# A change to a kernel

A Trainium2 kernel in raw Bass. Each change is traced through the code before it is run; then its result is given, and at the end why.

## The inputs

From the reference program:

~~~python
D_MODEL = 1024
BATCH = 1
SEQ = 256
DEPTH = 2
NSA_HEADS = 8
NSA_GROUPS = 2
NSA_HPG = NSA_HEADS // NSA_GROUPS
NSA_DK = 64
NSA_DV = 64
CMP_BLOCK = 32
CMP_STRIDE = 16
SLC_BLOCK = 64
N_SELECT = 16
WINDOW = 512
MLA_HEADS = 8
MLA_NOPE = 64
MLA_ROPE = 32
MLA_V = 64
MLA_Q_RANK = 384
MLA_KV_RANK = 256
ROPE_THETA = 10000.0
D_FF = 2816
N_MOD = 9
Q_BLOCK = 128
NORM_EPS = 1e-6
IN_SPLITS = (
    NSA_HEADS * NSA_DK,
    NSA_GROUPS * NSA_DK,
    NSA_GROUPS * NSA_DV,
    NSA_GROUPS * NSA_DK,
    NSA_GROUPS * NSA_DV,
    NSA_GROUPS * NSA_DK,
    NSA_GROUPS * NSA_DV,
    3 * NSA_HEADS,
    MLA_Q_RANK,
    MLA_KV_RANK,
    MLA_ROPE,
    2 * D_MODEL,
)
IN_TOTAL = sum(IN_SPLITS)
DEPTH_2 = 1
CONV_WIDTH = 512
CONV_K = 3
N_HEADS = 8
HEAD_DIM = 64
ATTN_WIDTH = N_HEADS * HEAD_DIM
N_GROUPS = 4
EXPERTS_PER_GROUP = 8
N_EXPERTS = N_GROUPS * EXPERTS_PER_GROUP
TOP_K_IN_GROUP = 2
D_EXPERT = 256
EPS = 1e-6
_drawn_inputs = setup_inputs
def setup_inputs(seed=0):
    out = dict(first_inputs(seed))
    for name, value in second_inputs(seed + 1).items():
        if name != "x":
            out[name + "_2"] = value
    return out
def setup_inputs(seed=0):
    import zlib
    import numpy as np
    out = dict(_drawn_inputs(seed))
    spreads = {}
    factors = {'cmpk_pe': 4.185,
     'mla_q_norm': 8.0,
     'mla_kv_norm': 8.0,
     'norm1_w_2': 5.949,
     'b_forget_2': 35.576,
     'q_norm_w_2': 56.18,
     'k_norm_w_2': 54.486,
     'norm2_w_2': 26.826,
     'b_router_group_2': 39.31,
     'b_router_expert_2': 52.04}
    for name, (base, spread) in spreads.items():
        noise = np.random.default_rng([zlib.crc32(name.encode()), seed]).standard_normal(out[name].shape)
        drawn = base * np.exp(spread * noise) if base else spread * noise
        out[name] = __import__('jax').numpy.asarray(drawn.astype(out[name].dtype))
    for name, factor in factors.items():
        out[name] = (out[name] * factor).astype(out[name].dtype)
    return out
~~~

## The kernel

This version passes the check below. Parts that the changes do not touch are left out, as marked.

~~~python
import numpy as np
from contextlib import ExitStack
import concourse.bass as bass
from concourse import mybir
F32 = mybir.dt.float32
F32R = mybir.dt.float32r
BF16 = mybir.dt.bfloat16
ALU = mybir.AluOpType
ACT = mybir.ActivationFunctionType
AX = mybir.AxisListType
P = 128
S = 256
T = S // P
D = 1024
KD = D // P
DEPTH = 2
# ... lines 17 to 19 left out
F_UNIT = 256
D_FF = 2816
FFN_UNITS = D_FF // F_UNIT
# ... lines 23 to 31 left out
BLK = 2048
UNIT = 3 * BLK
MIX_IN_UNITS, MERGE_UNITS = 6, 3
LAYER_UNITS = 2 * FFN_UNITS + MIX_IN_UNITS + MERGE_UNITS
HYB_IN_UNITS = 7
HYB_U0 = DEPTH * LAYER_UNITS
MOE_U0 = HYB_U0 + HYB_IN_UNITS + MERGE_UNITS
# ... lines 39 to 44 stand in the diff
C_CQ, C_CKV, C_KR, C_GN, C_KC, C_KS, C_KW, C_Q, C_V = 0, 384, 640, 672, 696, 952, 1080, 1208, 1720
PROJ = C_V
MIX_COLS = 1976
U2_COLS = MIX_COLS - 2 * 768
UQ_OFF = 3520
HYB_QKV = 1536
# ... lines 51 to 58 stand in the diff
SLOPES = [2.0 ** (-8.0 * (h + 1) / HEADS) for h in range(HEADS)]
CHAIN_PER_LAYER = 64
def program(nc, stream, experts, ada, consts, vecs, layer_vecs, cmp_w1, fnorm, x_in, out):
    ctx = ExitStack()
    with ctx:
# ... lines 64 to 71 left out
        uT_hi = sb("uT_hi", [P, KD, S], F32R)
        uT_lo = sb("uT_lo", [P, KD, S], F32R)
        gate_bc = sb("gate_bc", [P, D])
        ada_w = sb("ada_w", [P, 2, KD, ADA_COLS])
        ada_sum = sb("ada_sum", [P, ADA_COLS])
        cst = sb("cst", [P, K_ALL])
        vec = sb("vec", [P, V_ALL])
# ... lines 79 to 110 left out
        ss, ms, sq, rstd = stat[:, 0:2], stat[:, 2:4], stat[:, 4:6], stat[:, 6:8]
# ... lines 112 to 118 left out
        xn, uTf, diag = at(0, T, D), at(2048, KD, S), at(4096, KD, P)
        first_w = [ada_w[:, 0], ada_w[:, 1]] + [at(5120 + i * KD * ADA_COLS, KD, ADA_COLS) for i in range(3)]
        act_g, hid = at(6144, T, F_UNIT), at(6656, T, F_UNIT)
# ... lines 122 to 148 left out
        fn_bc = at(8192, D)
# ... lines 150 to 177 left out
        usf = [at(2048 + i * D, KD, P) for i in range(EXPERT_GROUPS)]
        us_hi = [rat(1024, KD, P), uT_hi[:, :, 0:P], uT_hi[:, :, P:S], rat(1024, KD, P)]
        us_lo = [rat(2048, KD, P), uT_lo[:, :, 0:P], uT_lo[:, :, P:S], rat(2048, KD, P)]
# ... lines 181 to 185 left out
        ACC, GU, HT, MOD = bank[0:4], bank[4:6], bank[6], bank[7]
# ... lines 187 to 198 left out
        x_ready, ss_done, ms_done, sq_done = sem("x_ready"), sem("ss_done"), sem("ms_done"), sem("sq_done")
        rstd_done, xn_done = sem("rstd_done"), sem("xn_done")
# ... lines 201 to 203 left out
        gu0_done, silu_done, h_done = sem("gu0_done"), sem("silu_done"), sem("h_done")
# ... lines 205 to 247 left out
        def gate_place(i, k):
            at_ = 3 * UNIT + BLK + (i * KD + k) * 512
# ... lines 250 to 252 left out
        def expert_place(half, odd, j, order):
# ... lines 254 to 257 left out
            return raw[:, (r - 3) * BLK:(r - 2) * BLK], landed[r - 3], (MOE_U0 + turn_) * 16 + 16
# ... lines 259 to 264 left out
        def _(sp):
            sp.dma_start(cst[:, :], consts).then_inc(cst_landed, 16)
            sp.dma_start(vec[:, :], vecs).then_inc(cst_landed, 16)
            for st in range(ADA_STEPS):
# ... lines 269 to 274 left out
                if st >= ADA_STEPS - 3:
                    j = st - (ADA_STEPS - 3)
                    sp.dma_start(raw[:, j * BLK:(j + 1) * BLK], stream[j]).then_inc(landed[j], 16)
            def load_stream(first, end):
                with sp.Fori(first, end) as i:
                    for r in range(3):
                        sp.wait_ge(split_done, i * 3 + r - 2)
                        sp.dma_start(raw[:, r * BLK:(r + 1) * BLK], stream[i * 3 + r]).then_inc(landed[r], 16)
            def load(half, odd, i, j, at_, order=LAST_BEHIND, again=True):
# ... lines 284 to 291 left out
            def load_rest(half, n, at_):
                with sp.Fori(0, n // 2 - 1) as i:
# ... lines 294 to 303 left out
            sp.wait_ge(mod_step, STAGES * ADA_STEPS + 1)
# ... lines 305 to 311 left out
            with sp.If(sp.value_load(further[0:1, 1:2], min_val=0, max_val=1) > 0):
                load_first(EXPERTS // 2, first_block, True)
                load_rest(EXPERTS // 2, PER_GROUP, first_block)
                sp.wait_ge(x_ready, 2 * (3 * DEPTH + 5))
            sp.wait_ge(x_ready, 2 * (3 * DEPTH + 4))
# ... lines 317 to 319 left out
        def _(pool):
            first_pair = ADA_STEPS // 2
            def load(n, slot):
                pool.dma_start(ada_w[:, slot], ada[n]).then_inc(ada_landed[slot], 16)
            def step(pair, slot, c0, ahead):
# ... lines 325 to 328 left out
                nc.gpsimd.tensor_tensor(w, w, c_act[:, c0:c0 + 8].unsqueeze(2).to_broadcast([P, KD, ADA_COLS]),
# ... lines 330 to 340 left out
            pool.wait_ge(mod_step, ADA_STEPS + 1)
            load(ADA_STEPS, 0)
            load(ADA_STEPS + 1, 1)
            pool.wait_ge(c_ready, 1)
            c2_pair, end_pair = DEPTH * 3 * ADA_STEPS // 2, STAGES * ADA_STEPS // 2
            with pool.Fori(first_pair, c2_pair) as pair:
                for slot in range(2):
                    step(pair, slot, 0, True)
            with pool.Fori(c2_pair, end_pair - 1) as pair:
# ... lines 350 to 354 left out
        def _(act):
            def split(u, js, order=IN_LINE):
                for j in js:
                    r = (order[j] + 3) % 3
                    act.wait_ge(landed[r], (u + (order[j] - r) // 3) * 16 + 16)
                    act.wait_ge(used[j], u + 1)
                    act.activation(w_hi[:, j * BLK:(j + 1) * BLK], raw[:, r * BLK:(r + 1) * BLK], ACT.Copy).then_inc(hi_done, 1)
            def expert_split(half, odd, js, order=LAST_BEHIND):
                for j in js:
# ... lines 364 to 366 left out
                    act.activation(w_hi[:, j * BLK:(j + 1) * BLK], place, ACT.Copy).then_inc(hi_done, 1)
            def rms_squares(q, late=None):
                for t in range(T):
                    act.wait_ge(x_ready, 2 * q + t + 1)
                    act.activation(xn[:, t], x[:, t], ACT.Square, accum_out=ss[:, t:t + 1]).then_inc(ss_done, 1)
                    act.wait_ge(ms_done, 2 * q + t + 1)
                    act.activation(sq[:, t:t + 1], ms[:, t:t + 1], ACT.Sqrt).then_inc(sq_done, 1)
                    if late is not None:
                        split(late, (t,))
            def norm(q, n, late=None):
                rms_squares(q, late)
                act.wait_ge(mod_ready, n + 1)
                for b in range(4):
                    if b % 2 == 0:
                        act.wait_ge(uT_psum, 4 * n + b + 2)
                        for k in (2 * b + 2, 2 * b + 3):
                            e = act.activation(uTf[:, k], ACC[b + 1][:, (k % 2) * S:(k % 2) * S + S], ACT.Identity,
                                               scale=modf[:, 8 + k:9 + k], bias=modf[:, k:k + 1])
                        e.then_inc(uTf_done_a, 1)
                        act.wait_ge(uTf_done_v, 2 * n + b // 2 + 1)
                    else:
                        act.wait_ge(uTf_done_a, 2 * n + b // 2 + 1)
                    act.activation(uT_hi[:, 2 * b:2 * b + 2], uTf[:, 2 * b:2 * b + 2], ACT.Copy).then_inc(uT_hi_done, 1)
                for h, g in enumerate((HT, GU[1])):
                    act.wait_ge(gate_psum, 2 * n + h + 1)
                    act.activation(gate_bc[:, h * 512:(h + 1) * 512], g[:, :], ACT.Copy).then_inc(gate_ready, 1)
            def silu(u, f):
                act.wait_ge(gu0_done, f + 1)
                act.activation(act_g[:, 0], GU[0][:, 0:F_UNIT], ACT.Silu).then_inc(silu_done, 1)
                act.wait_ge(used[1], u + 2)
                act.activation(act_g[:, 1], GU[1][:, 0:F_UNIT], ACT.Silu).then_inc(silu_done, 1)
            def h_split(f):
                act.wait_ge(hT_psum, f + 1)
                act.activation(hT_hi[:, :, :], HT[:, :].rearrange("p (f s) -> p f s", f=2), ACT.Copy).then_inc(hT_hi_done, 1)
            def ffn(u0, f0, n):
                split(u0 + 1, (0,), LAST_BEHIND)
# ... lines 403 to 415 stand in the diff
                split(u0 + 2, (0,))
                for b in range(4):
                    act.wait_ge(yT_psum, 4 * m + b + 1)
# ... lines 419 to 440 left out
            act.activation(c_act[:, :], vec[:, V_C:V_C + 16], ACT.Silu).then_inc(c_ready, 1)
            for j in range(2):
                act.wait_ge(landed[j], 16)
# ... lines 444 to 450 stand in the diff
                ffn(l * LAYER_UNITS, l * 2 * FFN_UNITS, FFN_UNITS)
                norm(l * 3 + 1, l * 3 + 1)
                split(u_mix, (2,))
# ... lines 454 to 517 left out
                    act.wait_ge(oT_psum, l * 4 + b + 1)
                    act.activation(oT_hi[b // 2][:, 2 * (b % 2):2 * (b % 2) + 2], bank[3 + b][:, :].rearrange("p (c s) -> p c s", c=2),
                                   ACT.Copy).then_inc(oT_hi_done, 1)
                merge(u_mix + MIX_IN_UNITS, l)
# ... lines 522 to 528 stand in the diff
            u = HYB_U0
            split(u, (2,))
            for m in range(HYB_IN_UNITS):
                if m + 1 < HYB_IN_UNITS:
# ... lines 533 to 567 left out
            for b in range(2):
                act.wait_ge(kh_psum, b + 1)
                act.activation(kT_h[:, 2 * b:2 * b + 2], bank[2 + 2 * b][:, :].rearrange("p (c s) -> p c s", c=2), ACT.Copy,
                               scale=vec[:, V_KN:V_KN + 1]).then_inc(kh_ready, 1)
# ... lines 572 to 579 left out
            norm(q6 + 2, n6 + 1)
# ... lines 581 to 595 left out
            def picks_out(n, tiles):
# ... lines 597 to 602 left out
                act.activation(sparse_w[:, 0:tiles], GU[1][:, 64:64 + tiles * PER_GROUP].rearrange("p (i e) -> p i e", i=tiles),
# ... lines 604 to 607 left out
            def sparse_unit(half, odd, first=False, last=False):
                if not first:
                    sparse_h_split(half * 2 + (MOE_F0 + odd - 1))
                if not last:
                    expert_split(*after(half, odd), (0,))
                act.wait_ge(used[1], half * 2 + (MOE_U0 + odd + 2))
                act.activation(act_g[:, 0], GU[0][:, 0:F_UNIT], ACT.Silu).then_inc(silu_done, 2)
                if not last:
                    expert_split(*after(half, odd), (1,))
                expert_split(half, odd, (2,), IN_LINE if last else LAST_BEHIND)
# ... lines 618 to 622 left out
            def expert_group(n, beside, first=False, last=False):
# ... lines 624 to 628 left out
                with act.Fori(0, halves - 1) as i:
                    sparse_unit(i + half, 1)
                    sparse_unit(i + (half + 1), 0)
                sparse_unit(half + halves - 1, 1, last=last)
                if last:
# ... lines 634 to 655 left out
        def _(dve):
            V = nc.vector
            links = [0, 0]
            def link(ins, layer=None):
                links[0] += 1
                ins.then_inc(chain, 1)
                dve.wait_ge(chain, links[1] + links[0])
            def split(u, js, order=IN_LINE):
                for j in js:
                    b, r = slice(j * BLK, (j + 1) * BLK), (order[j] + 3) % 3
                    dve.wait_ge(hi_done, u * 3 + order[j] + 1)
                    V.tensor_tensor(w_lo[:, b], raw[:, r * BLK:(r + 1) * BLK], f32(w_hi[:, b]), ALU.subtract).then_inc(split_done, 1)
            def expert_split(half, odd, js, order=LAST_BEHIND):
                for j in js:
                    b, place = slice(j * BLK, (j + 1) * BLK), expert_place(half, odd, j, order)[0]
                    dve.wait_ge(hi_done, (half * 2 + (MOE_U0 + odd)) * 3 + (order[j] + 1))
                    V.tensor_tensor(w_lo[:, b], place, f32(w_hi[:, b]), ALU.subtract).then_inc(split_done, 1)
            def rms(q, t):
                c = slice(t, t + 1)
                dve.wait_ge(ss_done, 2 * q + t + 1)
                V.tensor_scalar(ms[:, c], ss[:, c], 1.0 / D, EPS, ALU.mult, ALU.add).then_inc(ms_done, 1)
                dve.wait_ge(sq_done, 2 * q + t + 1)
                V.reciprocal(rstd[:, c], sq[:, c]).then_inc(rstd_done, 1)
                dve.wait_ge(rstd_done, 2 * q + t + 1)
            def modulation(n, gain=None, half=1.0):
                dve.wait_ge(mod_step, n * ADA_STEPS + ADA_STEPS + 1)
                link(V.tensor_tensor(modf[:, :], MOD[:, 0:24], vec[:, bass.ds(V_BADA + n * 24, 24)], ALU.add))
                e = V.tensor_scalar(modf[:, 8:16], modf[:, 8:16], 1.0, None, ALU.add)
                if gain is not None:
                    link(e)
                    e = V.tensor_tensor(modf[:, 8:16], modf[:, 8:16], gain, ALU.mult)
                e.then_inc(mod_ready, 1)
                for k in range(KD):
                    d = V.tensor_scalar(diag[:, k], ident, modf[:, 16 + k:17 + k], half, ALU.mult, ALU.mult)
                d.then_inc(diag_done, 1)
                dve.wait_ge(mod_ready, n + 1)
            def norm_tile(q, t):
                rms(q, t)
                V.tensor_scalar(xn[:, t], x[:, t], rstd[:, t:t + 1], None, ALU.mult).then_inc(xn_done, 1)
            def norm(q, n, tiles=range(T), late=None):
                for t in tiles:
                    norm_tile(q, t)
                for b in (0, 2):
                    dve.wait_ge(uT_psum, 4 * n + b + 1)
                    for k in (2 * b, 2 * b + 1):
                        e = V.tensor_scalar(uTf[:, k], ACC[b][:, (k % 2) * S:(k % 2) * S + S], modf[:, 8 + k:9 + k], modf[:, k:k + 1],
                                            ALU.mult, ALU.add)
                    e.then_inc(uTf_done_v, 1)
                for b in range(4):
                    dve.wait_ge(uT_hi_done, 4 * n + b + 1)
                    V.tensor_tensor(uT_lo[:, 2 * b:2 * b + 2], uTf[:, 2 * b:2 * b + 2], f32(uT_hi[:, 2 * b:2 * b + 2]),
# ... lines 707 to 721 stand in the diff
                                ALU.subtract).then_inc(hT_ready, 1)
            def x_update(n, done, banks=ACC, between=lambda: None):
                for t in range(T):
                    if t == 0:
                        dve.wait_ge(first_tile, n + 1)
                    else:
                        between()
                        dve.wait_ge(*done)
                    for h in range(2):
                        m = V.tensor_tensor(upd[:, t, h], banks[2 * t + h][:, :], gate_bc[:, h * 512:(h + 1) * 512], ALU.mult)
# ... lines 732 to 750 stand in the diff
                for t in range(T):
                    dve.wait_ge(pa_psum, 2 * m + t + 1)
                    for h in range(2):
                        e = V.tensor_tensor(y[:, t, h * 512:(h + 1) * 512], gates[h][:, t], ACC[2 * t + h][:, :], ALU.mult)
# ... lines 755 to 769 left out
                following()
                split(u0 + 2, (2,))
                def rest():
                    between()
                    if more:
                        split(u0 + 3, (0,))
                x_update(stage, (used[1], u0 + 4), between=rest)
# ... lines 777 to 835 left out
            for j in range(2):
                b = slice(j * BLK, (j + 1) * BLK)
                dve.wait_ge(hi_done, j + 1)
                V.tensor_tensor(w_lo[:, b], raw[:, b], f32(w_hi[:, b]), ALU.subtract).then_inc(split_done, 1)
# ... lines 840 to 850 stand in the diff
                split(u_mix, (2,))
                split(u_mix + 1, (0, 1))
                dve.wait_ge(w_done, l * 7 + 1)
# ... lines 854 to 966 left out
                    V.tensor_tensor(oT_lo[b // 2][:, 2 * (b % 2):2 * (b % 2) + 2], bank[3 + b][:, :].rearrange("p (c s) -> p c s", c=2),
                                    f32(oT_hi[b // 2][:, 2 * (b % 2):2 * (b % 2) + 2]), ALU.subtract).then_inc(oT_ready, 1)
                dve.wait_ge(w_evac_a, l * 9 + 9)
# ... lines 970 to 986 stand in the diff
            split(u, (2,))
            for m in range(HYB_IN_UNITS):
                if m + 1 < HYB_IN_UNITS:
# ... lines 990 to 1006 left out
            V.tensor_scalar(qk_gain[:, 0:1], vec[:, V_QN:V_QN + 1], DH ** -0.5, None, ALU.mult)
            V.tensor_scalar(qk_ss, qk_ss, 1.0 / DH, EPS, ALU.mult, ALU.add).then_inc(qkn_ms, 1)
            dve.wait_ge(w_evac_a, DEPTH * 9 + 9)
            bf = vec[:, V_BF:V_BF + 8].unsqueeze(1).to_broadcast([P, T, 8])
# ... lines 1011 to 1031 left out
            for j in range(3):
                for c in range(4):
                    w = vec[:, V_CONV + 3 * c + j:V_CONV + 3 * c + j + 1]
# ... lines 1035 to 1057 left out
            merge(um, DEPTH, n6, gate_sets_h, lambda: modulation(n6 + 1, gain=vec[:, V_N2:V_N2 + 8]),
                  lambda: norm_tile(q6 + 2, 0), more=False)
            norm(q6 + 2, n6 + 1, (1,))
            def gathered(n, i):
                dve.wait_ge(us_psum, 2 * n + 2)
                for k in range(4, KD):
# ... lines 1064 to 1073 left out
            br = vec[:, V_BR:V_BR + 36].unsqueeze(1).to_broadcast([P, T, 36])
# ... lines 1075 to 1098 left out
            V.tensor_copy(g_total, GU[1][:, 0:4])
            link(V.tensor_tensor(g_cum[:, :, :], GU[1][:, 4:12].rearrange("p (t g) -> p t g", t=T), g_sel[:, :, :], ALU.mult))
# ... lines 1101 to 1128 left out
            def sparse_unit(half, odd, i, e, first=False, last=False):
                if not first:
                    sparse_h_split(half * 2 + (MOE_F0 + odd - 1))
                if not last:
                    expert_split(*after(half, odd), (0,))
                dve.wait_ge(silu_done, (half * 2 + (MOE_F0 + odd)) * 2 + 2)
                V.scalar_tensor_tensor(hid[:, 0], act_g[:, 0], sparse_w[:, i, bass.ds(e, 1)], GU[0][:, F_UNIT:2 * F_UNIT],
                                       ALU.mult, ALU.mult).then_inc(h_done, 2)
                if not last:
                    expert_split(*after(half, odd), (1,))
                expert_split(half, odd, (2,), IN_LINE if last else LAST_BEHIND)
            def expert_group(n, i, beside, first=False, last=False):
# ... lines 1141 to 1143 left out
                with dve.Fori(0, halves - 1) as e:
                    sparse_unit(e + half, 1, i, e * 2 + 1)
                    sparse_unit(e + (half + 1), 0, i, e * 2 + 2)
                sparse_unit(half + halves - 1, 1, i, PER_GROUP - 1, last=last)
                if last:
# ... lines 1149 to 1160 left out
            x_update(n6 + 1, (spread_done, 1), SPREAD)
            with dve.If(dve.value_load(further[0:1, 1:2], min_val=0, max_val=1) > 0):
# ... lines 1163 to 1172 left out
                x_update(n6 + 2, (spread_done, 2), SPREAD)
        @block.tensor
        def _(pe):
# ... lines 1176 to 1179 left out
            def need(u, seen, off, n, order=IN_LINE):
                for j in range(off // BLK, (off + n - 1) // BLK + 1):
                    if j not in seen:
                        pe.wait_ge(split_done, u * 3 + order[j] + 1)
                        seen.add(j)
            def mm3(dst, xh, xl, off, n, first, last):
                pe.matmul(dst, xh, w_hi[:, off:off + n], start=first, stop=False, skip_group_check=True)
                pe.matmul(dst, xh, w_lo[:, off:off + n], start=False, stop=False, skip_group_check=True)
                return pe.matmul(dst, xl, w_hi[:, off:off + n], start=False, stop=last, skip_group_check=True)
            def tok(t):
                return slice(t * P, (t + 1) * P)
            def ada_step(n, col, first=None):
                if first is not None:
                    pe.wait_ge(mod_ready, first)
                pe.wait_ge(ada_ready, n - ADA_STEPS + 1)
                for h in range(2):
                    m = pe.matmul(MOD[:, bass.ds(col + h, 1)], ada_sum[:, h * P:(h + 1) * P], ones[:, 0:1],
                                  start=True, stop=True, skip_group_check=True)
                m.then_inc(mod_step, 1)
            def columns(u, ncol, b0, ada_n=None, ada_c=0, stage=None, off0=0, close=(0, 1, 2), first_of=None):
                seen, n2 = set(), ncol - 512
                m = None
                for k in range(KD):
                    off = off0 + k * ncol
                    need(u, seen, off, ncol)
                    if first_of is not None and k % 2 == 0:
                        pe.wait_ge(uT_ready, 4 * first_of + k // 2 + 1)
                    for t in range(T):
                        m = mm3(bank[b0 + t][:, 0:min(512, ncol)], uT_hi[:, k, tok(t)], uT_lo[:, k, tok(t)], off, min(512, ncol),
                                k == 0, k == KD - 1)
                        if n2 > 0:
                            dst = bank[b0 + 2][:, t * n2:(t + 1) * n2]
                            m = mm3(dst, uT_hi[:, k, tok(t)], uT_lo[:, k, tok(t)], off + 512, n2, k == 0 and t == 0, k == KD - 1)
                    for j in close:
                        if k < KD - 1 and off < (j + 1) * BLK <= off + ncol:
                            m.then_inc(used[j], 1)
                    if ada_n is not None and k == 3:
                        ada_step(ada_n, ada_c, stage)
                m.then_inc(w_done, 1)
                for j in close:
                    if (j + 1) * BLK > off0 + (KD - 1) * ncol:
                        release(used[j])
                if ada_n is not None:
                    ada_step(ada_n + 1, ada_c + 2)
# ... lines 1224 to 1230 stand in the diff
                        if t == T - 1:
                            m.then_inc(uT_psum, 1)
# ... lines 1233 to 1242 stand in the diff
                    if first_of is not None and t == 1 and k == 0:
                        pe.wait_ge(gate_ready, 2 * first_of + 2)
                    m = mm3(GU[t][:, :], uT_hi[:, k, tok(t)], uT_lo[:, k, tok(t)], k * 512, 512, k == 0, k == KD - 1)
                    if k == KD - 1 and t == 0:
                        m.then_inc(gu0_done, 1)
                    if t == T - 1 and k in (3, 7):
                        m.then_inc(used[k // 4], 1)
            def turn(f):
                pe.wait_ge(h_done, f * 2 + 2)
                for t in range(T):
                    for c in range(2):
                        m = pe.transpose(HT[:, c * S + t * P:c * S + (t + 1) * P], hid[:, t, c * P:(c + 1) * P], ident)
# ... lines 1255 to 1261 stand in the diff
                                False, last and c == 1)
                    if last and (t, c) == (0, 1):
# ... lines 1264 to 1281 stand in the diff
                seen = {}
                for t in range(T):
                    pe.wait_ge(*ready[t])
                    for k, (u, off) in enumerate(chunks):
                        need(u, seen.setdefault(str(u), set()), off, D)
# ... lines 1287 to 1291 left out
            def merge(u0, m, close2):
# ... lines 1293 to 1305 left out
                for half in range(2):
                    for t in range(T):
                        for k in range(4 * half, 4 * half + 4):
                            u, off = (u1, BLK + k * D) if k < 4 else (u2, (k - 4) * D)
                            need(u, seen.setdefault(str(u), set()), off, D)
# ... lines 1311 to 1314 left out
                            for h in range(2):
                                e = mm3(ACC[2 * t + h][:, :], yT_hi[:, k, tok(t)], yT_lo[:, k, tok(t)], off + h * 512, 512, k == 0, k == KD - 1)
                            if (t, k) == (0, KD - 1):
                                e.then_inc(first_tile, 1)
                            elif t == T - 1 and k % 2 == 1:
                                e.then_inc(used[off // BLK], 1)
# ... lines 1321 to 1343 left out
            def pv_job(j0, jobs, j, v_copied):
                kind, qt, g = jobs[j]
                pe.wait_ge(pt_copied_a, j0 + j + 1)
                if v_copied is not None:
# ... lines 1348 to 1381 left out
            def turn_rows(dst, src, cols, parts=P):
                for t in range(T):
                    m = pe.transpose(dst[0:parts, t * P:(t + 1) * P], src(t, cols), ident)
# ... lines 1385 to 1390 left out
            for st in range(ADA_STEPS):
                slot = st % len(first_w)
                pe.wait_ge(first_landed[slot], 16 * (st // len(first_w)) + 16)
                for h in range(2):
                    for k in range(KD):
                        m = pe.matmul(MOD[:, 2 * st + h:2 * st + h + 1], first_w[slot][:, k, h * P:(h + 1) * P], c_act[:, k:k + 1],
                                      start=k == 0, stop=k == KD - 1, skip_group_check=True)
                m.then_inc(mod_step, 1)
            with pe.Fori(0, DEPTH) as l:
                u_mix = l * LAYER_UNITS + FFN_UNITS
                norm(l * 3, l * 3)
                ffn(l * LAYER_UNITS, l * 2 * FFN_UNITS, FFN_UNITS, l * 3, l * 3 + 1)
                norm(l * 3 + 1, l * 3 + 1)
                stage = l * 3 + 2
                for m in range(2):
                    if m == 1:
                        pe.wait_ge(gate_ready, l * 6 + 4)
                    columns(u_mix + m, 768, 3 * m, stage * ADA_STEPS + 2 * m, 4 * m, stage if m == 0 else None,
                            first_of=l * 3 + 1 if m == 0 else None)
                pe.wait_ge(w_evac_a, l * 9 + 2)
                pe.wait_ge(w_evac_v, l * 3 + 1)
                columns(u_mix + 2, U2_COLS, 0, stage * ADA_STEPS + 4, 8, close=(0,))
                src = lambda t, cols: proj[:, t, cols]
# ... lines 1414 to 1474 left out
                seen = set()
                for b in range(4):
                    for k in range(3):
                        off = UQ_OFF + k * 768 + (b % 2) * 384
                        need(u_mix + 2, seen, off, 384)
# ... lines 1480 to 1487 left out
                need(u_mix + 3, set(), 0, BLK)
# ... lines 1489 to 1524 left out
                seen = {m: set() for m in (3, 4, 5)}
                def beside(j):
# ... lines 1527 to 1530 left out
                    for i, k in GATE_CHUNKS[j]:
                        m, off = gate_place(i, k)
                        need(u_mix + m, seen[m], off, 512)
                        for t in range(T):
                            e = mm3(bank[2 + t][:, :], uT_hi[:, k, tok(t)], uT_lo[:, k, tok(t)], off, 512, k == 0, k == KD - 1)
                        if k % 4 == 3:
                            e.then_inc(used[off // BLK], 1)
                        if k == KD - 1:
                            release(w_done)
                    if j % 2 == 1:
                        ada_step(stage * ADA_STEPS + 6 + j // 2, 12 + j - 1)
# ... lines 1542 to 1551 left out
                norm(l * 3 + 2, l * 3 + 2)
                ffn(l * LAYER_UNITS + FFN_UNITS + MIX_IN_UNITS + MERGE_UNITS, l * 2 * FFN_UNITS + FFN_UNITS, FFN_UNITS, l * 3 + 2, l * 3 + 3)
            n6, u = 3 * DEPTH, HYB_U0
            norm(n6, n6 + 1)
            evac_a = [2, 4, 6, 8, 9, 10, 11]
            for m in range(HYB_IN_UNITS):
                if m == 1:
                    pe.wait_ge(gate_ready, 2 * n6 + 2)
# ... lines 1560 to 1562 left out
                columns(u + m, 768 if m < 6 else 520, 3 * (m % 2), (n6 + 1) * ADA_STEPS + 2 * m if m < 6 else None, 4 * m,
                        n6 + 1 if m == 0 else None, first_of=n6 if m == 0 else None)
# ... lines 1565 to 1603 left out
            norm(n6 + 1, n6 + 2)
            pe.wait_ge(uT_ready, 4 * n6 + 8)
            pe.wait_ge(gate_ready, 2 * n6 + 4)
            need(um + 2, set(), 2 * BLK, BLK)
            for t in range(T):
                for k in range(KD):
                    m = mm3(HT[:, 64 * t:64 * t + 36], uT_hi[:, k, tok(t)], uT_lo[:, k, tok(t)], 2 * BLK + 36 * k, 36, k == 0, k == KD - 1)
# ... lines 1611 to 1613 left out
            pe.matmul(GU[1][:, 0:4], ones, g_sel[:, 0], start=True, stop=False, skip_group_check=True)
            pe.matmul(GU[1][:, 0:4], ones, g_sel[:, 1], start=False, stop=True, skip_group_check=True)
            pe.matmul(GU[1][:, 4:8], tri[:, 0:P], g_sel[:, 0], start=True, stop=True, skip_group_check=True)
            pe.matmul(GU[1][:, 8:12], ones, g_sel[:, 0], start=True, stop=False, skip_group_check=True)
            pe.matmul(GU[1][:, 8:12], tri[:, 0:P], g_sel[:, 1], start=False, stop=True, skip_group_check=True).then_inc(count_psum, 1)
            def gather(i):
                for k in range(KD):
                    for t in range(T):
                        m = pe.matmul(bank[GATHER_BANKS[i][k // 4]][:, (k % 4) * P:(k % 4 + 1) * P], xn[:, t, k * P:(k + 1) * P], pick[:, t, i],
# ... lines 1623 to 1630 left out
            def gather_weights(tiles):
                for i in range(tiles):
                    for t in range(T):
                        m = pe.matmul(GU[1][:, 64 + i * PER_GROUP:64 + (i + 1) * PER_GROUP], pick[:, t, i], e_w[:, t],
                                      start=t == 0, stop=t == T - 1, skip_group_check=True)
                m.then_inc(sw_psum, 1)
            def sparse_gate_up(u, n, i, first=False):
                seen = set()
                for k in range(KD):
                    need(u, seen, k * 512, 512, IN_LINE if first else LAST_BEHIND)
                    if k % 4 == 0:
                        pe.wait_ge(us_ready, 2 * n + k // 4 + 1)
                    m = mm3(GU[0][:, :], us_hi[i][:, k], us_lo[i][:, k], k * 512, 512, k == 0, k == KD - 1)
                    if k in (3, 7):
                        m.then_inc(used[k // 4], 1)
            def sparse_turn(f):
                pe.wait_ge(h_done, f * 2 + 2)
                for c in range(2):
                    m = pe.transpose(HT[:, c * P:(c + 1) * P], hid[:, 0, c * P:(c + 1) * P], ident)
                m.then_inc(hT_psum, 1)
            def sparse_down(u, f, order=LAST_BEHIND, done=False, clear=False):
                pe.wait_ge(hT_ready, f + 1)
                need(u, set(), 2 * BLK, BLK, order)
                for c in range(2):
                    for h in range(2):
                        m = mm3(ACC[h][:, :], hTs_hi[:, c], hTs_lo[:, c], 2 * BLK + c * D + h * 512, 512, False, done and c == 1)
# ... lines 1657 to 1662 left out
            def spread(n, i, first, last):
                pe.wait_ge(ys_ready, n + 1)
                for t in range(T):
                    for h in range(2):
                        m = pe.matmul(SPREAD[2 * t + h][:, :], pick_T[:, i, tok(t)], y_s[n][:, h * 512:(h + 1) * 512],
                                      start=first, stop=last, skip_group_check=True)
                    if last:
                        m.then_inc(first_tile if t == 0 else spread_done, 1)
            def expert_group(n, i, beside, first=False, last=False):
# ... lines 1672 to 1684 left out
                with pe.Fori(2, PER_GROUP) as e:
# ... lines 1686 to 1688 left out
                if last:
# ... lines 1690 to 1715 left out
            with pe.If(pe.value_load(further[0:1, 1:2], min_val=0, max_val=1) > 0):
                pe.wait_ge(x_ready, 2 * (3 * DEPTH + 4))
# ... lines 1718 to 1742 left out
    half = ROPE // 2
# ... lines 1744 to 1754 left out
def kernel(**inputs):
# ... lines 1756 to 1769 left out
    def put_ffn(gate, up, down):
        gu = np.concatenate([rows(gate), rows(up)], axis=2)
        put(gu, rows(down))
    def put_merge(wa, wb, wo, tail=None):
# ... lines 1774 to 1776 left out
        put(ro[:, 4:8], *([] if tail is None else [rows(tail)]))
    splits = np.cumsum([512, 128, 128, 128, 128, 128, 128, 24, 384, 256, 32])
    for l in range(DEPTH):
        for f in range(FFN_UNITS):
            s_ = slice(f * F_UNIT, (f + 1) * F_UNIT)
# ... lines 1782 to 1789 left out
        put(rows(a["mla_w_uk"][l]), rows(a["mla_w_uv"][l]), sets[:, :2 * BLK])
        put(sets[:, 2 * BLK:5 * BLK])
        put(sets[:, 5 * BLK:])
        put_merge(a["w_branch_a"][l], a["w_branch_b"][l], a["w_out"][l])
        for f in range(FFN_UNITS):
            s_ = slice(f * F_UNIT, (f + 1) * F_UNIT)
            put_ffn(a["ffn2_gate"][l][:, s_], a["ffn2_up"][l][:, s_], a["ffn2_down"][l][s_])
    xi, cb, cc, q, k, v, fl, ga, gb = np.split(a["w_in_2"][0], np.cumsum([512] * 6 + [8, D]), axis=1)
# ... lines 1798 to 1803 left out
        put_ffn(a["w_gate_2"][0, e], a["w_up_2"][0, e], a["w_down_2"][0, e])
    assert at[0] == MOE_U0 + EXPERTS
    places = np.array([[3 * u + j for j in range(3)] for u in range(MOE_U0)])
    ffn_starts = [(l * LAYER_UNITS + o, FFN_UNITS) for l in range(DEPTH) for o in (0, LAYER_UNITS - FFN_UNITS)]
# ... lines 1808 to 1815 stand in the diff
    w_ada = np.concatenate([a["w_ada"].reshape(DEPTH, D, 3, 3 * D).transpose(0, 2, 1, 3).reshape(-1, D, 3 * D),
                            a["w_ada_2"][0].reshape(D, 2, 3 * D).transpose(1, 0, 2)], axis=0)
    ada = np.ascontiguousarray(w_ada.reshape(STAGES, P, KD, ADA_STEPS, ADA_COLS).transpose(0, 3, 1, 2, 4)
                               .reshape(STAGES * ADA_STEPS, P, KD, ADA_COLS))
    def cols(v):
        return v.reshape(-1, P).T
    vecs = np.zeros((P, V_ALL), np.float32)
# ... lines 1823 to 1829 stand in the diff
    vecs[:, V_KN] = np.tile(a["k_norm_w_2"][0], 2)
    vecs[:, V_BF:V_BF + 8] = a["b_forget_2"][0][None, :]
    vecs[:, V_BR:V_BR + 36] = np.concatenate([a["b_router_group_2"][0], a["b_router_expert_2"][0]])[None, :]
    layer_vecs = np.zeros((DEPTH, P, L_ALL), np.float32)
    cmp_w1 = np.zeros((DEPTH, P, 2, CMP_STRIDE * DH), np.float32)
    for l in range(DEPTH):
# ... lines 1836 to 1841 left out
        layer_vecs[l, :, L_QN:L_QN + 3] = cols(a["mla_q_norm"][l])
        layer_vecs[l, :, L_KVN:L_KVN + 2] = cols(a["mla_kv_norm"][l])
    arrays = {
        "weight_stream": stream, "expert_blocks": experts, "ada_steps": ada, "shape_constants": shape_constants(), "vectors": vecs,
# ... lines 1846 to 1855 left out
~~~

## The check

Each version is built for the chip and then run in the instruction-level simulator with its race detector on. The run must end, and the outputs must be finite and agree with the reference within bounds. A version can fail by a data race, a semaphore race, a deadlock, NaN or inf, wrong values, a read of memory that it has not written, or a refusal by the build. The simulator fills memory that was never written with NaN and refuses most reads of bytes that still belong to an earlier tile.

## Change 1, to the kernel above

~~~diff
--- before.py
+++ after.py
@@ -39,6 +39,7 @@
 MOE_F0 = DEPTH * 2 * FFN_UNITS
 TILE_GROUPS = EXPERT_GROUPS + 1
 IN_LINE, LAST_BEHIND = (0, 1, 2), (-1, 0, 4)
+LAST_UNIT = (-1, 0, 3)
 ADA_COLS = 256
 ADA_STEPS = 3 * D // ADA_COLS
 STAGES = 3 * DEPTH + 2
@@ -51,8 +52,8 @@
 K_ID, K_ONE, K_DIST, K_MASK, K_CMPB, K_COS, K_SIN, K_VALID, K_TRI, K_TIE8, K_TIE4, K_PLACE, K_BASE = np.cumsum(
     [0, 128, 128, 384, 384, 256, 64, 64, 2, 256, 64, 16, 128]).tolist()
 K_ALL = K_BASE + EXPERT_GROUPS
-V_C, V_BADA, V_N1, V_N2, V_CONV, V_QN, V_KN, V_BF, V_BR = np.cumsum(
-    [0, 16, STAGES * 24, 8, 8, 12, 1, 1, 8]).tolist()
+V_C, V_BADA, V_GAIN, V_HALF, V_N2, V_CONV, V_QN, V_KN, V_BF, V_BR = np.cumsum(
+    [0, 16, STAGES * 24, 8 * DEPTH, DEPTH, 8, 12, 1, 1, 8]).tolist()
 V_ALL = V_BR + 36
 L_PE, L_W2, L_QN, L_KVN = 0, 32, 160, 163
 L_ALL = 165
@@ -403,13 +404,18 @@
                 silu(u0, f0)
                 split(u0 + 1, (1,), LAST_BEHIND)
                 split(u0, (2,), LAST_BEHIND)
-                with act.Fori(1, n) as i:
+                with act.Fori(1, n - 1) as i:
                     h_split(f0 + i - 1)
                     split(u0 + i + 1, (0,), LAST_BEHIND)
                     silu(u0 + i, f0 + i)
                     split(u0 + i + 1, (1,), LAST_BEHIND)
                     split(u0 + i, (2,), LAST_BEHIND)
+                h_split(f0 + n - 2)
+                split(u0 + n, (0,), LAST_BEHIND)
+                split(u0 + n - 1, (2,), LAST_UNIT)
+                silu(u0 + n - 1, f0 + n - 1)
                 h_split(f0 + n - 1)
+                split(u0 + n, (1,))
             def merge(u0, m):
                 split(u0, (2,))
                 split(u0 + 1, (0, 1, 2))
@@ -444,7 +450,7 @@
                 act.activation(w_hi[:, j * BLK:(j + 1) * BLK], raw[:, j * BLK:(j + 1) * BLK], ACT.Copy).then_inc(hi_done, 1)
             with act.Fori(0, DEPTH) as l:
                 u_mix = l * LAYER_UNITS + FFN_UNITS
-                act.wait_ge(x_ready, l * 6 + 2)
+                act.wait_ge(x_ready, l * 6 + 1)
                 act.dma_start(lvec[:, :], layer_vecs[l]).then_inc(lvec_landed, 16)
                 act.dma_start(cmpw[:, :, 0:CMP_STRIDE * DH], cmp_w1[l]).then_inc(lvec_landed, 16)
                 norm(l * 3, l * 3)
@@ -522,7 +528,7 @@
                 norm(l * 3 + 2, l * 3 + 2, late=u_mix + MIX_IN_UNITS + MERGE_UNITS)
                 ffn(l * LAYER_UNITS + FFN_UNITS + MIX_IN_UNITS + MERGE_UNITS, l * 2 * FFN_UNITS + FFN_UNITS, FFN_UNITS)
             q6, n6 = 3 * DEPTH, 3 * DEPTH
-            act.wait_ge(x_ready, 2 * q6 + 2)
+            act.wait_ge(x_ready, 2 * q6 + 1)
             act.dma_start(fn_bc, fnorm).then_inc(fn_landed, 16)
             rms_squares(q6)
             norm(q6 + 1, n6)
@@ -707,15 +713,10 @@
                                     ALU.subtract).then_inc(uT_ready, 1)
                 if late is not None:
                     split(late, (1,))
-            def hidden(f, weight):
+            def hidden(f):
                 for t in range(T):
                     dve.wait_ge(silu_done, f * 2 + t + 1)
-                    up = GU[t][:, F_UNIT:2 * F_UNIT]
-                    if weight is None:
-                        h = V.tensor_tensor(hid[:, t], act_g[:, t], up, ALU.mult)
-                    else:
-                        h = V.scalar_tensor_tensor(hid[:, t], act_g[:, t], dense_w[:, t, bass.ds(weight, 1)], up, ALU.mult, ALU.mult)
-                    h.then_inc(h_done, 1)
+                    V.tensor_tensor(hid[:, t], act_g[:, t], GU[t][:, F_UNIT:2 * F_UNIT], ALU.mult).then_inc(h_done, 1)
             def h_split(f):
                 dve.wait_ge(hT_hi_done, f + 1)
                 V.tensor_tensor(hT_lo[:, :, :], HT[:, :].rearrange("p (f s) -> p f s", f=2), f32(hT_hi[:, :, :]),
@@ -732,19 +733,24 @@
                     link(m)
                     xt = x[:, t].rearrange("p (h c) -> p h c", h=2)
                     V.tensor_tensor(xt, xt, upd[:, t], ALU.add).then_inc(x_ready, 1)
-            def ffn(u0, f0, n, stage, following, between=lambda: None, moe=False):
+            def ffn(u0, f0, n, stage, following, between):
                 split(u0 + 1, (0,), LAST_BEHIND)
-                hidden(f0, 0 if moe else None)
+                hidden(f0)
                 split(u0 + 1, (1,), LAST_BEHIND)
                 split(u0, (2,), LAST_BEHIND)
-                with dve.Fori(1, n) as i:
+                with dve.Fori(1, n - 1) as i:
                     h_split(f0 + i - 1)
                     split(u0 + i + 1, (0,), LAST_BEHIND)
-                    hidden(f0 + i, i if moe else None)
+                    hidden(f0 + i)
                     split(u0 + i + 1, (1,), LAST_BEHIND)
                     split(u0 + i, (2,), LAST_BEHIND)
+                h_split(f0 + n - 2)
+                split(u0 + n, (0,), LAST_BEHIND)
+                following()
+                split(u0 + n - 1, (2,), LAST_UNIT)
+                hidden(f0 + n - 1)
                 h_split(f0 + n - 1)
-                following()
+                split(u0 + n, (1,))
                 x_update(stage, (used[2], u0 + n + 1), between=between)
             def merge(u0, m, stage, gates, following, between, more=True):
                 split(u0, (2,))
@@ -840,11 +846,13 @@
             dve.wait_ge(x_landed, 16)
             dve.wait_ge(cst_landed, 32)
             V.memset(stat[:, 0:2], 0.0).then_inc(x_ready, 2)
+            modulation(0, half=0.5)
+            norm_tile(0, 0)
+            links_before = links[0]
             with dve.Fori(0, DEPTH) as l:
-                links[:] = [0, l * CHAIN_PER_LAYER]
+                links[:] = [0, l * CHAIN_PER_LAYER + links_before]
                 u_mix = l * LAYER_UNITS + FFN_UNITS
-                modulation(l * 3, half=0.5)
-                norm(l * 3, l * 3)
+                norm(l * 3, l * 3, (1,))
                 ffn(l * LAYER_UNITS, l * 2 * FFN_UNITS, FFN_UNITS, l * 3, lambda: modulation(l * 3 + 1),
                     lambda: norm_tile(l * 3 + 1, 0))
                 norm(l * 3 + 1, l * 3 + 1, (1,))
@@ -970,17 +978,19 @@
                 merge(u_mix + MIX_IN_UNITS, l, l * 3 + 1, gates_m, lambda: modulation(l * 3 + 2, half=0.5), lambda: norm_tile(l * 3 + 2, 0))
                 norm(l * 3 + 2, l * 3 + 2, (1,), late=u_mix + MIX_IN_UNITS + MERGE_UNITS)
                 ffn(l * LAYER_UNITS + FFN_UNITS + MIX_IN_UNITS + MERGE_UNITS, l * 2 * FFN_UNITS + FFN_UNITS, FFN_UNITS,
-                    l * 3 + 2, lambda: None)
+                    l * 3 + 2, lambda: modulation(l * 3 + 3, gain=vec[:, bass.ds(V_GAIN + l * 8, 8)], half=vec[:, bass.ds(V_HALF + l, 1)]),
+                    lambda: norm_tile(l * 3 + 3, 0))
                 assert links[0] <= CHAIN_PER_LAYER
                 if links[0] < CHAIN_PER_LAYER:
                     V.memset(pad, 0.0).then_inc(chain, CHAIN_PER_LAYER - links[0])
-            links[:] = [0, DEPTH * CHAIN_PER_LAYER]
+            links[:] = [0, DEPTH * CHAIN_PER_LAYER + links_before]
             q6, n6 = 3 * DEPTH, 3 * DEPTH
-            modulation(n6, gain=vec[:, V_N1:V_N1 + 8])
             dve.wait_ge(fn_landed, 16)
             for t in range(T):
-                rms(q6, t)
-                V.scalar_tensor_tensor(x[:, t], x[:, t], rstd[:, t:t + 1], fn_bc, ALU.mult, ALU.mult).then_inc(x_ready, 1)
+                if t > 0:
+                    norm_tile(q6, t)
+                dve.wait_ge(xn_done, 2 * q6 + t + 1)
+                V.tensor_tensor(x[:, t], xn[:, t], fn_bc, ALU.mult).then_inc(x_ready, 1)
             dve.wait_ge(x_ready, 2 * (q6 + 2))
             norm(q6 + 1, n6)
             u = HYB_U0
@@ -1224,7 +1234,7 @@
             def norm(n, q):
                 pe.wait_ge(x_ready, 2 * q + 2)
                 for t in range(T):
-                    pe.wait_ge(xn_done, 2 * n + t + 1)
+                    pe.wait_ge(xn_done, 2 * q + t + 1)
                     for b in range(4):
                         for k in (2 * b, 2 * b + 1):
                             m = pe.transpose(ACC[b][:, (k % 2) * S + t * P:(k % 2) * S + (t + 1) * P], xn[:, t, k * P:(k + 1) * P], ident)
@@ -1233,10 +1243,12 @@
                 pe.wait_ge(diag_done, n + 1)
                 for h, b in enumerate((HT, GU[1])):
                     pe.matmul(b[:, :], ones, diag[:, 4 * h:4 * h + 4], start=True, stop=True).then_inc(gate_psum, 1)
-            def gate_up(u, first_of=None):
+            def gate_up(u, first_of=None, middle=None):
                 seen = set()
                 order = [(k, t) for k in range(KD) for t in range(T)] if first_of is None else [(k, t) for t in range(T) for k in range(KD)]
                 for k, t in order:
+                    if middle is not None and (k, t) == (KD // 2, 0):
+                        middle()
                     need(u, seen, k * 512, 512, LAST_BEHIND if first_of is None else IN_LINE)
                     if first_of is not None and t == 0 and k % 2 == 0:
                         pe.wait_ge(uT_ready, 4 * first_of + k // 2 + 1)
@@ -1255,7 +1267,7 @@
                 m.then_inc(hT_psum, 1)
             def down(u, f, last=False):
                 pe.wait_ge(hT_ready, f + 1)
-                need(u, set(), 2 * BLK, BLK, LAST_BEHIND)
+                need(u, set(), 2 * BLK, BLK, LAST_UNIT if last else LAST_BEHIND)
                 for t, c in [(t, c) for t in range(T) for c in range(2)]:
                     for h in range(2):
                         m = mm3(ACC[2 * t + h][:, :], hT_hi[:, c, tok(t)], hT_lo[:, c, tok(t)], 2 * BLK + c * D + h * 512, 512,
@@ -1264,18 +1276,21 @@
                         m.then_inc(first_tile, 1)
                 m.then_inc(used[2], 1)
             def ffn(u0, f0, n, nn, stage):
+                ada_step(stage * ADA_STEPS, 0, stage)
                 gate_up(u0, nn)
-                if stage is not None:
-                    ada_step(stage * ADA_STEPS, 0, stage)
-                    ada_step(stage * ADA_STEPS + 1, 2)
+                ada_step(stage * ADA_STEPS + 1, 2)
                 for b in range(4):
                     pe.matmul(ACC[b][:, :], zeros[:, 0:P], zeros[:, :], start=True, stop=False, skip_group_check=True)
-                with pe.Fori(1, n) as i:
+                with pe.Fori(1, n - 1) as i:
                     turn(f0 + i - 1)
                     gate_up(u0 + i)
-                    if stage is not None:
-                        ada_step(stage * ADA_STEPS + i + 1, i * 2 + 2)
+                    ada_step(stage * ADA_STEPS + i + 1, i * 2 + 2)
                     down(u0 + i - 1, f0 + i - 1)
+                def finish():
+                    ada_step(stage * ADA_STEPS + n, 2 * n)
+                    down(u0 + n - 2, f0 + n - 2)
+                turn(f0 + n - 2)
+                gate_up(u0 + n - 1, middle=finish)
                 turn(f0 + n - 1)
                 down(u0 + n - 1, f0 + n - 1, last=True)
             def half_product(lhs, chunks, closes, ready, done):
@@ -1808,8 +1823,8 @@
     for u0, n in ffn_starts:
         for u in range(u0, u0 + n + 1):
             for j in range(3):
-                if (u, j) not in ((u0, 0), (u0, 1), (u0 + n, 2)):
-                    places[u, j] = 3 * u + LAST_BEHIND[j]
+                if (u, j) not in ((u0, 0), (u0, 1), (u0 + n, 1), (u0 + n, 2)):
+                    places[u, j] = 3 * u + (LAST_UNIT if u == u0 + n - 1 else LAST_BEHIND)[j]
     blocks = units.reshape(-1, P, 3, BLK).transpose(0, 2, 1, 3).reshape(-1, P, BLK)
     stream, experts = np.empty((MOE_U0 * 3, P, BLK), np.float32), np.ascontiguousarray(blocks[MOE_U0 * 3:])
     stream[places.reshape(-1)] = blocks[:MOE_U0 * 3]
@@ -1823,7 +1838,8 @@
     vecs[:, V_C:V_C + 8] = a["c"][0].reshape(P, KD)
     vecs[:, V_C + 8:V_C + 16] = a["c_2"][0].reshape(P, KD)
     vecs[:, V_BADA:V_BADA + STAGES * 24] = cols(np.concatenate([a["b_ada"].reshape(-1), a["b_ada_2"].reshape(-1)]))
-    vecs[:, V_N1:V_N1 + 8] = cols(a["norm1_w_2"][0])
+    vecs[:, V_GAIN:V_HALF - 8], vecs[:, V_HALF - 8:V_HALF] = 1, cols(a["norm1_w_2"][0])
+    vecs[:, V_HALF:V_HALF + DEPTH - 1], vecs[:, V_HALF + DEPTH - 1] = 0.5, 1
     vecs[:, V_N2:V_N2 + 8] = cols(a["norm2_w_2"][0])
     vecs[:, V_CONV:V_CONV + 12] = a["conv_w_2"][0].reshape(3, 4, P).transpose(2, 1, 0).reshape(P, 12)
     vecs[:, V_QN] = np.tile(a["q_norm_w_2"][0], 2)
~~~

### Trace

1. Hunks in order.
- `LAST_UNIT = (-1, 0, 3)` is a third block order.
- The `V_` offsets lose `V_N1` and gain `V_GAIN` (16 columns) and `V_HALF` (2).
- ACT `ffn`: the loop ends at n-2 and the last unit is unrolled, touching `hi_done`, `used`, `landed`.
- ACT waits for `lvec`, `cmpw` and `fn_bc` fall from `+ 2` to `+ 1` on `x_ready`.
- DVE: `hidden` loses its weight; `ffn` is unrolled, with `following()` (`modf`, `diag`, bank MOD) inside the last unit; `modulation(0)` and `norm_tile(0, 0)` leave the loop; chain base is shifted; the second ffn gets a `modulation` with register offsets; the q6 norm goes through `xn`.
- PE: `norm` waits on `xn_done` by q; `gate_up` gets `middle`; `down` uses `LAST_UNIT`; the ada steps move.
- Host: `places` and `vecs`.

2. Is `places` still a permutation? Let L = u0+n-1, N = L+1. (L-1,2) sits at 3(L-1)+4 = 3L+1, (N,0) at 3N-1 = 3L+2, (L,2) at 3L+3, (N,1) at 3N+1 = 3L+4 and (N,2) at 3L+5. There are no gaps or doubles. Units 30 and 31 meet two ffns: (31,0) at 92, (30,2) at 93, (31,1) at 94, (32,0) at 95, (32,1) at 96, (31,2) at 97. Sound.

3. Do ACT and DVE split in that order? With u0=0, n=11 the prologue takes positions 2, 3, 4. Trip i=1 takes 5, 6, 7; i=5 takes 17, 18, 19; the last trip, i=9, takes 29, 30, 31. The tail has `split(u0 + n, (0,), LAST_BEHIND)` = 32, `split(u0 + n - 1, (2,), LAST_UNIT)` = 33 and `split(u0 + n, (1,))` = 34. Next comes `split(u_mix, (2,))` = 35, or the next ffn's (u0+1,0) at 3N+2. The landed wait for position 33 has r = 0 and value (10+1)*16+16, the twelfth load of slot 0, which is 33 = 3*11. DVE waits `hi_done` at 34 and 35 likewise. PE's `need` for (N,1) in line waits 3N+2 = 35, exactly position 34 done. For (N,0) it waits 3N+1, later than needed. `down(last)` waits 3L+4 = 34. All agree.

4. Can the tail deadlock? ACT (N,0) waits `used[0]` ≥ 12, incremented by `gate_up(10)` at k=3, before `middle` at (4, 0). ACT (L,2) waits `used[2]` ≥ 11, from `down(9)` in `finish`. That `down` needs `hT_ready` for unit 9, from DVE's `h_split(f0 + n - 2)` before anything blocked, and (9,2), split in trip 9. DVE's `following()` waits `mod_step` for the twelfth step, the first thing in `finish`, needing only Pool's `ada_ready`. Then PE ends `gate_up`, `silu` runs, `hidden`, `turn(10)`, `h_split(10)`, and ACT (N,1) waits `used[1]` ≥ 12 from k=7. The chain closes.

5. Does `middle` disturb an accumulation? `gate_up` uses GU (banks 4, 5), `down` ACC (0-3), the ada step MOD (7). `first_mm` clears bits only in its own bank, as the Trainium skill's PSUM page states, so the open GU groups survive.

6. Ada steps: 0 and 1, then i+1 for i=1..9 gives 2..10, then step n = 11 in column 22. That is twelve steps. The early step 0 waits `mod_ready` ≥ stage, raised after `modulation(stage-1)` has read MOD through a linked op. DVE's MOD read of a stage precedes any later write.

7. Is something live where early `modulation` writes? `diag` is 4096..5119; `act_g` and `hid` are 6144..7167; `uT_hi` is its own tensor. The previous readers of `diag` and `modf` finished before ACT's gate copies, hence before the `silu_done` DVE has waited for. The places of `hT_hi` and `upd` are left out, but the former code wrote `diag` while the last `down` read `hT_hi`, and before `upd` was written, with `diag` read afterwards.

8. Modulation operands: `vec[:, bass.ds(V_HALF + l, 1)]` is a [P, 1] fp32 scalar beside fp32 `modf`; the Trainium skill's VectorE page asks two such scalars to share a dtype, and they do. Layer 0 reads gain 1, half 0.5 for stage 3; layer 1 reads `norm1_w_2` and 1 for stage 6. The cumsum has ten entries for ten names: 0, 16, 208, 224, 226, and so on. `vec` grows by 40 bytes.

9. Chain: `modulation(0)` links once, so base = 64l + 1, and the pad restores 64 per layer. The layer's count rises by one (one link out, two in). Whether it stays ≤ 64 rests on left-out lines; the assert would refuse otherwise.

10. `x_ready` and `xn_done`: tile 0 of stage 2 gives 7; DVE's `between` then waits `ss_done` 7, which ACT gives after `x_ready` ≥ 7. The lowered wait, l*6+1 = 7, lets ACT arrive; +2 would hang. At q6 ACT waits 13, Squares tile 0, then 14. `xn_done` is 14 after q6, 16 after q=7, 18 after q=8; PE waits 2q+t+1, up to 16 and 18. `V.tensor_tensor(x[:, t], xn[:, t], fn_bc, ALU.mult)` follows a wait on `xn_done` and on `fn_landed`. ACT's next Square over `xn[:, 0]` waits `x_ready` 15, raised by that read. Values match up to rounding.

11. What may the earlier DMAs hit? `lvec` and `cmpw` stay live across ffn1's `x_update`, so they cannot share bytes with `upd` or the ffn buffers; their old readers are in the previous mixer. `fn_bc` is different: it is 8192..9215, filled once `x_ready` is 13, while tile 1 of the last `down` and `upd[:, 1]` may be active. It clears `xn`, `diag`, `act_g` and `hid`. Whether `upd` or `hT_hi` reaches 8192 is in left-out lines and stays open.

12. Is tile 0 normalised exactly once per stage? The prologue does q=0, `between` does each later one, and `norm(l * 3, l * 3, (1,))` does only tile 1. Final q6: `if t > 0`. Yes.

13. Weighing: orders, counts and banks all agree, and no printed line gives a fault. The riskiest new access is the `fn_bc` DMA beside the second tile's update; the printed `fn_bc = at(8192, D)` keeps it apart from every printed live buffer, though `upd` is unprinted. A data race there is the main alternative, then the chain assert. The forecast is a pass.

Verdict before the run: it passes the check (chance of passing: 79 in 100).

### Result

The version passed the check.

## Why change 1 passed

A near version deadlocked:

~~~text
DeadlockException: Deadlock detected!
simulate(): machine quiescent with 9 timeline(s) still parked — deadlock:
  Core 0: DVE waits for ACT, ACT waits for DVE.
  The program has branches, so an instruction said to be still to come may never run.
  Core 0: DVE is stuck at I-3277 (TensorScalarPtr, kernel.py:682): ss_done (Sem129) is 6 and must be >= 7. ACT I-651 (Activation, kernel.py:372) adds 1 on each pass of its loop, and ACT is stuck in that loop at I-9096; 11 more instructions would add to it.
[cut]
~~~

From that version to this one:

~~~diff
--- before.py
+++ after.py
@@ -451,5 +451,5 @@
             with act.Fori(0, DEPTH) as l:
                 u_mix = l * LAYER_UNITS + FFN_UNITS
-                act.wait_ge(x_ready, l * 6 + 2)
+                act.wait_ge(x_ready, l * 6 + 1)
                 act.dma_start(lvec[:, :], layer_vecs[l]).then_inc(lvec_landed, 16)
                 act.dma_start(cmpw[:, :, 0:CMP_STRIDE * DH], cmp_w1[l]).then_inc(lvec_landed, 16)
@@ -529,5 +529,5 @@
                 ffn(l * LAYER_UNITS + FFN_UNITS + MIX_IN_UNITS + MERGE_UNITS, l * 2 * FFN_UNITS + FFN_UNITS, FFN_UNITS)
             q6, n6 = 3 * DEPTH, 3 * DEPTH
-            act.wait_ge(x_ready, 2 * q6 + 2)
+            act.wait_ge(x_ready, 2 * q6 + 1)
             act.dma_start(fn_bc, fnorm).then_inc(fn_landed, 16)
             rms_squares(q6)
~~~

The easiest place to break was the first tile handed across the layer edge. The second ffn now passes `lambda: norm_tile(l * 3 + 3, 0)`, and `x_update` runs `between()` after tile 0's `x_ready` increment but before tile 1's. At the end of layer 0 `x_ready` is 2 from the memset, 4 from stages 0 and 1, and 1 from tile 0 of stage 2, so 7. DVE then waits in `rms` for `ss_done` ≥ 7, and only ACT's Square for stage 3, tile 0 gives it.

The near version's ACT first waits at the loop top for `x_ready` ≥ l*6+2 = 8. The eighth increment is tile 1's, which stands behind DVE's wait. The message prints `ss_done` 6, needed 7, with DVE and ACT waiting for each other. The printed part does not name ACT's semaphore. The diff settles it: of the two lines that differ only the loop-top wait is inside ACT's loop, and with both waits lowered the kernel passes.

With `l * 6 + 1` ACT passes at 7, issues its two DMAs and squares tile 0. The last layer has the same shape: `2 * q6 + 1` = 13 is met by tile 0 of stage 5, where 14 would not be; that second cycle alone is not run. The rule comes from the code: a wait may not ask for an increment queued behind the wait it must release. The earlier DMAs met no race in the simulator; the chip is not run.

The trace in hindsight. Step 10 decided it: it counts `x_ready` 7 against `ss_done` 7, says that "+2 would hang", and gives 13 and 14 at q6. The near run bears out the first of these. One statement proves false. Step 12 says that `between` does tile 0 of each stage after q=0, but at q=7 the printed `norm(q6 + 1, n6)` does both tiles itself. Its conclusion, that tile 0 is normalised exactly once per stage, still holds. Step 11 left open whether the earlier `fn_bc` DMA meets `upd` or `hT_hi`; the pass settles that for the simulator's race detector. Step 9 left open whether the layer's links stay within 64; the assert held. Step 4 rests on left-out lines: ACT needs `used[0]` ≥ 12 while `gate_up(10)` gives only the eleventh increment of the first ffn, so one must come from an unprinted start release. Step 7 also leans on the unprinted places of `hT_hi` and `upd`.

To carry over. When one tile's normalisation is moved across a loop edge to before the next tile's update, recount every wait on the partner engine at the top of the next trip and after the loop: none may ask for an increment queued behind the wait it must release.
